# A change to a kernel

A Trainium2 kernel in Tile. Each change is traced through the code before it is run; then its result is given, and at the end why.

## The inputs

From the reference program:

~~~python
D_MODEL = 2048
BATCH = 1
SEQ = 256
DEPTH = 1
N_BRANCH = 4
BRANCH_W = 512
ML_HEADS = 4
ML_DQK = 64
ML_DV = 128
ML_CHUNK = 128
ML_CONV = 3
ATT_WINDOW = (128, 512, 2048)
ATT_DIL = (1, 4, 16)
ATT_NGROUP = 3
ATT_HEADS = 8
ATT_DH = 64
ATT_W = ATT_NGROUP * ATT_HEADS * ATT_DH
SG_CHUNK = 128
SG_GROUPS = 4
SG_DG = BRANCH_W // SG_GROUPS
POOL_WINDOWS = (2, 4, 8, 16)
POOL_DG = BRANCH_W // len(POOL_WINDOWS)
N_EGROUPS = 4
EXP_PER_GROUP = 8
N_EXPERTS = N_EGROUPS * EXP_PER_GROUP
TOP_K = 2
D_EXPERT = 512
MOE_BLOCK = 128
ALPHA = (2.0 * DEPTH) ** 0.25
BETA = (8.0 * DEPTH) ** -0.25
LN_EPS = 1e-5
NEG = -1e30
IN_SIZES = (ML_HEADS * ML_DQK, ML_HEADS * ML_DQK, ML_HEADS * ML_DV, ML_HEADS * ML_DV, 2 * 2 * ML_HEADS,
            ATT_W, ATT_W, ATT_W, BRANCH_W, BRANCH_W, BRANCH_W)
D_IN = sum(IN_SIZES)
IN_SPLITS = tuple(int(c) for c in np.cumsum(IN_SIZES)[:-1])
kernel_name = "hybrid_bidir_mlstm_dilattn_sgmlp_pool_hmoe"
_first_inputs = setup_inputs
~~~

The reference program's inputs, by name, type and shape:

~~~text
x: float32 [1, 256, 2048]
w_in: float32 [1, 2048, 7696]
ml_conv_w: float32 [1, 3, 512]
ml_gate_b: float32 [1, 2, 2, 4]
ml_norm_w: float32 [1, 512]
sg_ln_g: float32 [1, 512]
sg_ln_b: float32 [1, 512]
sg_w: float32 [1, 4, 128, 128]
sg_b: float32 [1, 4, 128]
pool_w: float32 [1, 4, 128, 128]
pool_scale: float32 [1, 512]
w_gate: float32 [1, 2048, 8192]
b_gate: float32 [1, 8192]
w_branch: float32 [1, 4, 512, 2048]
w_out: float32 [1, 2048, 2048]
ln1_g: float32 [1, 2048]
ln1_b: float32 [1, 2048]
w_router_group: float32 [1, 2048, 4]
b_router_group: float32 [1, 4]
w_router_expert: float32 [1, 2048, 32]
b_router_expert: float32 [1, 32]
w_exp_gate: float32 [1, 32, 2048, 512]
w_exp_up: float32 [1, 32, 2048, 512]
w_exp_down: float32 [1, 32, 512, 2048]
ln2_g: float32 [1, 2048]
ln2_b: float32 [1, 2048]
~~~

## The kernel

This version passes the check below. Parts that the changes do not touch are left out, as marked.

~~~python
from contextlib import ExitStack
from itertools import count
import concourse.bass as bass
import concourse.tile as tile
from concourse import mybir
from concourse.bass import ds
from concourse.masks import make_identity
from concourse._compat import with_exitstack
F32 = mybir.dt.float32
F32R = mybir.dt.float32r
I32 = mybir.dt.int32
BF = mybir.dt.bfloat16
AF = mybir.ActivationFunctionType
OP = mybir.AluOpType
AX = mybir.AxisListType.X
PSUM = bass.MemoryType.PSUM
P = 128
T = 256
D = 2048
KT = D // P
NB = 4
NE = 32
CAP = 64
DE = 512
ALPHA = 2.0 ** 0.25
EPS = 1e-5
NEG = -1e30
MQ, MV, MO, AQ, AK, AV, SU, SV, PP = 0, 512, 1024, 1552, 3088, 4624, 6160, 6672, 7184
KC = 2
RAWN, SPLN = 6, 3
IN_ORDER = [MQ, MV, MO, SU, SV, PP] + [c + 512 * g for c in (AV, AK, AQ) for g in range(3)]
MIXERS = 0, 2, 3, 1
RINGS, LATE, RESIDUAL = (5, 8, 3, 1, 1), 8, 3
TURN = (0, 5), (1, 8), (2, 1), (3, 1), (2, 2), (4, 1)
LAST = (0, 512), (512, 512), (1024, 512), (1536, 256), (1792, 256)
EARLY = 25, 40, 3
AHEAD = (0, 6, 12), (0, 6, 12), (0, 8), ()
WARM, START = 5, 40
@with_exitstack
def kernel_body(ctx: ExitStack, tc: tile.TileContext, a, out):
    nc = tc.nc
    V, S, G, PE = nc.vector, nc.scalar, nc.gpsimd, nc.tensor
    def pool(name, bufs=1, **kw):
        return ctx.enter_context(tc.tile_pool(name=name, bufs=bufs, **kw))
    loads_in_order = ExitStack()
    loads_in_order.enter_context(tc.manual_schedule(engines={mybir.EngineType.SP}))
# ... lines 47 to 50 left out
    splp = dense.enter_context(tc.tile_pool(name="splp", bufs=SPLN))
    rawp = dense.enter_context(tc.tile_pool(name="rawp", bufs=RAWN))
    bigm = dense.enter_context(tc.tile_pool(name="bigm", bufs=1))
    big = bigx.enter_context(tc.tile_pool(name="big", bufs=1))
    pacc = pool("pacc", 2, space=PSUM)
    psm = pool("psm", 4, space=PSUM)
    def big_tile(tag, dt, name):
        return big.tile([P, 4096], dt, tag=tag, name=name)
    def mid_tile(tag, dt, name):
        return bigm.tile([P, 12 * T if tag[-1] == "a" else 4 * T + 8], dt, tag=tag, name=name)
    def sm(name):
        return psm.tile([P, 512], F32, tag="sm", name=name)
    def acc2(name):
        return pacc.tile([P, 1024], F32, tag="acc", name=name)
    bg = []
    def tick():
        while bg:
            try:
                next(bg[0])
                return
            except StopIteration:
                bg.pop(0)
    def drain():
        while bg:
            tick()
    zeros = splp.tile([P, P], mybir.dt.bfloat16, tag="lo", name="zeros")
# ... lines 77 to 81 left out
    xl = big_tile("b2", F32R, "xl").rearrange("p (k t) -> p k t", k=KT)
    def split(hi, lo, src):
        S.activation(hi, src, AF.Copy)
        V.tensor_tensor(lo, src, hi.bitcast(F32), op=OP.subtract)
    def load_x(k0, n):
        r = rawp.tile([P, n, T], F32, tag="raw", name="xraw")
        nc.sync.dma_start(r, a["xT"].rearrange("(p k) t -> p k t", p=P)[:, k0:k0 + n])
        split(xh[:, k0:k0 + n], xl[:, k0:k0 + n], r)
    def load_split(view, k0, c0, xload=False):
        w = 512
        r = rawp.tile([P, KC, w], F32, tag="raw", name="wraw")
        h = splp.tile([P, KC, w], F32R, tag="hi", name="whi")
        l = splp.tile([P, KC, w], F32R, tag="lo", name="wlo")
# ... lines 95 to 100 left out
        if xload and k0 == KT - 2 * KC:
            started.append(G.tensor_copy(glob.tile([1, 1], F32, name="mark"), r[0:1, 0, 0:1]).ins)
# ... lines 103 to 121 left out
    def side_load(dst, src):
        with tc.issue_after(started[0]):
            nc.gpsimd.dma_start(dst, src)
    def next_block():
        while len(ready) < SPLN - 1:
            spec = next(blocks, None)
            if spec is None:
                break
            ready.append(load_split(*spec))
        return ready.pop(0)
# ... lines 132 to 174 left out
    ident = glob.tile([P, P], F32, name="ident")
    epsc = glob.tile([P, 1], F32, name="epsc")
    cols = glob.tile([P, 116], F32, name="cols")
# ... lines 178 to 181 left out
    wr = glob.tile([P, KT, 36], F32, name="wr")
    wrs = glob.tile([P, 2, 36], F32, name="wrs")
    g1k = glob.tile([P, KT], F32, name="g1k")
    b1k = glob.tile([P, KT], F32, name="b1k")
    rbias = glob.tile([1, 36], F32, name="rbias")
    def constants():
# ... lines 188 to 190 left out
        rows = rawp.tile([116, P], F32, tag="raw", name="rows")
# ... lines 192 to 198 left out
        pt = sm("pt_cols")
        PE.transpose(pt[:, :116], rows, ident[:116, :116])
        V.tensor_copy(cols, pt[:, :116])
    def router_constants():
# ... lines 203 to 210 left out
        ones = rawp.tile([P, P], F32, tag="raw", name="ones")
        G.memset(ones, 1.0)
        wtmp = rawp.tile([P, KT, 36], F32, tag="raw", name="wtmp")
# ... lines 214 to 219 left out
        pt = sm("pt_rs")
# ... lines 221 to 226 left out
    vap = pool_x.enter_context(tc.tile_pool(name="vap", bufs=1, side="right"))
    va = vap.tile([P, 3, 2, 512], F32, name="va")
    mixx = ExitStack()
    mix = mixx.enter_context(tc.tile_pool(name="mix", bufs=1, side="right"))
# ... lines 231 to 238 left out
    def conv_silu():
        for m in range(4):
            V.tensor_scalar(qk[:, m], qkp[:, m, 0:256], convw[:, m:m + 1], None, op0=OP.mult)
            for j in (1, 2):
                V.scalar_tensor_tensor(qk[:, m], qkp[:, m, j:j + 256], convw[:, 4 * j + m:4 * j + m + 1], qk[:, m],
                                       op0=OP.mult, op1=OP.add)
            yield
        S.activation(m5[:, 1032:2056], m5[:, 1032:2056], AF.Silu)
        V.tensor_scalar(m5[:, 1032:1544], m5[:, 1032:1544], 0.125, None, op0=OP.mult)
    NR = 64
    rt_ = lambda n: mix.tile([NR, T], F32, tag=n, name=n)
    gs = mix.tile([16, T], F32, name="gs")
    wgr = mix.tile([P, KT, 16], F32, name="wgr")
    wgs = mix.tile([P, KT, 48], F32R, name="wgs")
# ... lines 253 to 259 left out
        pg = sm("ps_gates")
# ... lines 261 to 267 left out
    acol = mix.tile([P, 2, NR], F32, name="acol")
    fcol = mix.tile([P, 2, NR], F32, name="fcol")
    def mlstm():
        zi, zf = rt_("zi"), rt_("zf")
        gb = mix.tile([NR, 2], F32, name="gb")
# ... lines 273 to 284 left out
        S.activation(e, e, AF.Exp, scale=-1.0)
        V.tensor_scalar(w, e, 1.0, None, op0=OP.add)
        yield
        S.activation(y, w, AF.Ln)
        V.tensor_scalar(w, w, 1.0, None, op0=OP.subtract)
        V.tensor_scalar(den, w, 0.0, None, op0=OP.is_equal)
        V.tensor_tensor(w, w, den, op=OP.add)
        yield
        V.tensor_tensor(y, y, den, op=OP.add)
        V.reciprocal(w, w)
        V.tensor_tensor(y, y, w, op=OP.mult)
        V.tensor_tensor(y, y, e, op=OP.mult)
        yield
        lf = den
        V.scalar_tensor_tensor(lf, zf, 0.0, y, op0=OP.min, op1=OP.subtract)
# ... lines 300 to 304 left out
        on = rt_("e")
        G.memset(on, 1.0)
        bc = rt_("w")
        V.tensor_tensor_scan(bc, on, fl2, 0.0, op0=OP.mult, op1=OP.add)
        aa = zi2
        V.tensor_tensor(aa, zi2, bc, op=OP.subtract)
        yield
        mm = rt_("y")
        V.tensor_tensor_scan(mm, aa, aa, 0.0, op0=OP.max, op1=OP.max)
        flr = rt_("fl2")
        V.tensor_tensor(flr, bc, mm, op=OP.add)
        S.activation(flr, flr, AF.Exp, scale=-1.0)
# ... lines 317 to 322 left out
        nm2 = mix.tile([P, T], F32R, name="nm2")
        twohot = mix.tile([P, NR], F32R, name="twohot")
# ... lines 325 to 333 left out
        stat = mix.tile([P, 8, 6], F32, name="stat")
        mv = mix.tile([P, 8, 2], F32, name="mv")
        sT, pT = {}, {}
        def weights(h, d):
            if d == 0:
# ... lines 339 to 343 left out
                sT[h] = mix.tile([P, 2, T], F32, tag="sT", name="sT", bufs=2)
# ... lines 345 to 348 left out
            for s in range(2):
                lo, hi = (s * P, T) if d == 0 else (0, (s + 1) * P)
                e1 = mix.tile([P, T], F32, tag="e1", name="e1", bufs=4)
# ... lines 352 to 359 left out
        def values(h, d):
# ... lines 361 to 368 left out
            for t in range(2):
                o = psn[:, t * 129:(t + 1) * 129]
                dn = mix.tile([P, 1], F32, tag="dn", name="dn", bufs=4)
# ... lines 372 to 389 left out
        rstd = mix.tile([P, 8], F32, name="rstd")
# ... lines 391 to 397 left out
        for h in range(4):
# ... lines 399 to 402 left out
            yt = mix.tile([P, T], F32, tag="yt", name="yt", bufs=2)
            V.scalar_tensor_tensor(yt, pt[:, :T], mlnw[:, h:h + 1], so[:, h], op0=OP.mult, op1=OP.mult)
            split(yh[:, 0, h], yl[:, 0, h], yt)
    sgw = mix.tile([P, 4, P], F32, name="sgw")
    sgr = {n: mix.tile([P, 512], F32, name=n) for n in ("sg_ln_g", "sg_ln_b", "sg_b")}
    def sg_constants():
        side_load(sgw, a["sg_wT"])
        for n, dst in sgr.items():
            r = rawp.tile([1, 512], F32, tag="raw", name="sgrow")
            side_load(r, a[n].rearrange("(o c) -> o c", o=1))
            G.partition_broadcast(dst, r)
            yield
    def spatial_gating():
        sstat = mix.tile([P, 2, 6], F32, name="sstat")
        smv = mix.tile([P, 2, 2], F32, name="smv")
        srs = mix.tile([P, 2], F32, name="srs")
# ... lines 419 to 429 left out
        for g in range(4):
# ... lines 431 to 433 left out
            yt = mix.tile([P, T], F32, tag="yt", name="yt", bufs=2)
# ... lines 435 to 439 left out
    pw = mix.tile([P, 4, P], F32, name="pw")
    pp = mix.tile([P, 4, 272], F32, name="pp")
    def pooling():
        ti = mix.tile([P, T], F32, name="ti")
        with tc.issue_after(started[0]):
            G.iota(ti, pattern=[[1, T]], base=0, channel_multiplier=0, allow_small_or_imprecise_dtypes=True)
        for g in range(4):
            h = 1 << g
            cnt = mix.tile([P, T], F32, tag="cnt", name="cnt")
            ct = mix.tile([P, T], F32, tag="ct", name="ct")
# ... lines 450 to 455 left out
            while w < 2 * h:
                n -= w
                nx = mix.tile([P, 272], F32, tag="win", name="win", bufs=2)
# ... lines 459 to 461 left out
            dd = mix.tile([P, T], F32, tag="ct", name="dd")
# ... lines 463 to 467 left out
            yt = mix.tile([P, T], F32, tag="yt", name="yt", bufs=2)
# ... lines 469 to 497 left out
    def v_rows(g, vT):
        for s in range(2):
            pt = sm("pt_v")
            for m in range(4):
                PE.transpose(pt[:, m * P:(m + 1) * P], vT[:, m, s * P:(s + 1) * P], ident)
            S.activation(va[:, g, s], pt, AF.Copy)
            yield
    for g in range(3):
        ps = dense_T(KT, xh, xl)
        vT = rawp.tile([P, 4, T], F32, tag="raw", name="vT")
# ... lines 508 to 513 left out
    att = attx.enter_context(tc.tile_pool(name="att", bufs=1, side="right", reuse_waits="tile"))
    jrow = att.tile([P, T], F32, name="jrow")
    nd = att.tile([P, 2, 512], F32, name="nd")
    icol = att.tile([P, 2], F32, name="icol")
    def distances():
# ... lines 519 to 521 left out
        pt = sm("pt_j")
# ... lines 523 to 527 left out
        for s in range(2):
            dist = att.tile([P, T], F32, tag="yta", name="dist", bufs=2)
# ... lines 530 to 534 left out
            dint = att.tile([P, P], I32, tag="dint", name="dint", bufs=2)
            V.tensor_copy(dint, dist[:, s * P:(s + 1) * P])
            for g, msk in ((1, 3), (2, 15)):
                o = nd[:, s, T + P * (g - 1):T + P * g]
                dm = att.tile([P, P], I32, tag="dint", name="dm", bufs=2)
                V.tensor_scalar(dm, dint, msk, None, op0=OP.bitwise_and)
                dmf = att.tile([P, P], F32, tag="sc", name="dmf", bufs=2)
# ... lines 542 to 548 left out
    qa, ka = (bigm.tile([P, 12, T], F32, tag=tag, name=nm) for tag, nm in (("m5a", "qa"), ("m6a", "ka")))
    q2 = [bigm.tile([P, 3, T], F32R, tag=tag, name="q2") for tag in ("m5b", "m6b")]
    k2 = att.tile([P, 2, 3, 2, T], F32R, name="k2")
# ... lines 552 to 561 left out
    def attention():
        sc, pT = {}, {}
        def parts(hp):
            S.activation(q2[0], qa[:, hp:12:4], AF.Copy)
            G.tensor_tensor(q2[1], qa[:, hp:12:4], q2[0].bitcast(F32), op=OP.subtract)
            for j in range(2):
                pr = slice(64 * j, 64 * j + 64)
                S.activation(k2[pr, 0, :, j], ka[pr, hp:12:4], AF.Copy)
                G.tensor_tensor(k2[pr, 1, :, j], ka[pr, hp:12:4], k2[pr, 0, :, j].bitcast(F32), op=OP.subtract)
        def scores(hp, s):
# ... lines 572 to 581 left out
            for j in range(2):
                slope = 2.0 ** (-(2 * hp + j + 1) / 3.0)
                t = att.tile([P, 512], F32, tag="sc", name="sc", bufs=2)
# ... lines 585 to 588 left out
                st = att.tile([P, 4], F32, tag="st", name="st", bufs=4)
# ... lines 590 to 594 left out
        def turn(hp, s, j):
            if s == 0:
                pT[hp, j] = att.tile([P, 2, 512], F32, tag="pT", name="pT", bufs=3)
            ptp = sm("pt_p")
            for b in range(4):
                PE.transpose(ptp[:, b * P:(b + 1) * P], sc[hp, s, j][:, b * P:(b + 1) * P], ident)
            S.activation(pT[hp, j][:, s], ptp, AF.Copy)
        def outputs(hp):
            po = sm("ps_o")
            blocks = [(0, 0, None), (0, 1, None)] + [(g, s, s) for g in (1, 2) for s in range(2)]
            for i, (g, kt, s) in enumerate(blocks):
                b = kt if g == 0 else g + 1
                for j in range(2):
                    h = 2 * hp + j
                    pr = slice(64 * j, 64 * j + 64)
                    o = po[pr, :T].rearrange("p (s q) -> p s q", s=2) if s is None else po[pr, s * P:(s + 1) * P]
                    src = pT[hp, j][:, :, b * P:(b + 1) * P] if s is None else pT[hp, j][:, s, b * P:(b + 1) * P]
                    PE.matmul(o, va[:, g, kt, 64 * h:64 * h + 64], src, start=(i == 0), stop=(i >= 4),
                              skip_group_check=True)
            yt = att.tile([P, T], F32, tag="yta", name="yta", bufs=2)
# ... lines 615 to 618 left out
        yield
        for i in range(len(units) + 1):
            if i < len(units):
                scores(*units[i])
                yield
                if i % 2 and i < 7:
                    parts(units[i][0] + 1)
            if i:
# ... lines 627 to 629 left out
                if i % 2 == 0:
                    outputs(units[i - 1][0])
                    yield
    rings, x1p, xk_p, ys_p, xe_p, hs_p, ex_p = [], [], [], [], [], [], []
    w1v = a["w_exp_gate"].rearrange("e (p k) f -> e p (k f)", p=P)
    w3v = a["w_exp_up"].rearrange("e (p k) f -> e p (k f)", p=P)
    w2v = a["w_exp_down"].rearrange("e (p k) c -> e p k c", p=P)
    def expert_loads():
        for p in range(NE // 2):
            for wv in (w1v, w3v):
                for k0 in range(0, KT, 4):
                    for j in range(2):
                        yield wv[2 * p + j][:, k0 * DE:(k0 + 4) * DE]
            if p == NE // 2 - 1:
                for c, w in LAST:
                    for j in range(2):
                        yield w2v[2 * p + j][:, :, c:c + w]
# ... lines 647 to 653 left out
    def places():
        turn = [i for i in TURN for i in [i[0]] * i[1]]
        index = (i for i in count() if i not in (15, 19, 20))
        slot = lambda i: rings[i].tile([P, 2048], F32, tag="er", name="er")
        for i in turn:
            n = next(index)
            if n == 16:
                yield 15, ys_p[0].tile([P, 2048], F32, tag="ys", name="er_ys")
            yield n, slot(i)
        for s in range(2):
            yield 19 + s, x1p[0].tile([P, D], F32, tag=f"x1{s}", name="er_x1")
        while True:
            for i in turn:
                yield next(index), slot(i)
    place = places()
    def prefetch():
        i, t = next(place)
        src = loads[i]
        nc.sync.dma_start(t if len(src.shape) == 2 else t[:, :src.shape[1] * src.shape[2]].rearrange("p (k c) -> p k c", k=src.shape[1]), src)
        loaded[i] = t
    def eload():
        while used[0] not in loaded:
            prefetch()
        used[0] += 1
        return loaded.pop(used[0] - 1)
    def early():
        for i in range(EARLY[1]):
            if i >= EARLY[0] and (i - EARLY[0]) % EARLY[2] == 0:
                prefetch()
            yield
    def quarters(t):
        return [t[:, q * 4 * T:(q + 1) * 4 * T].rearrange("p (k t) -> p k t", k=4) for q in range(t.shape[1] // (4 * T))]
    bg.append(attention())
    gat = att
    for db in range(4):
        mer = gat.tile([P, 4 * T], F32, tag="mer", name="mer")
        for i, n in enumerate(MIXERS):
            ps = dense_T(KT, xh, xl)
            sig = gat.tile([P, 4 * T], F32, tag="sig", name="sig")
            for m in range(4):
                e = n * 16 + db * 4 + m
                S.activation(sig[:, m * T:(m + 1) * T], ps[:, m * T:(m + 1) * T], AF.Sigmoid, bias=bgate[:, e:e + 1])
            if db == 0 and n == 1:
                drain()
            ps = dense_T(4, yh[:, n], yl[:, n])
            if i == 0:
                V.tensor_tensor(mer, sig, ps, op=OP.mult)
            else:
                V.tensor_tensor(sig, sig, ps, op=OP.mult)
                V.tensor_tensor(mer, mer, sig, op=OP.add)
# ... lines 704 to 707 left out
        if db == 0:
            attx.close()
            pool_x.close()
            rings.append(pool("ring_e", RINGS[0], side="right", reuse_waits="tile"))
            gatx = ExitStack()
            gat = gatx.enter_context(tc.tile_pool(name="gat", bufs=1, side="right", reuse_waits="tile"))
        if db == 2:
            bg.append(early())
    drain()
    gatx.close()
    bigx.close()
    x1p.append(pool("x1p", side="right", reuse_waits="tile"))
    rings.append(pool("ring_a", RINGS[1], side="right", reuse_waits="tile"))
    x1 = [x1p[0].tile([P, D], F32, tag=f"x1{s}", name="x1") for s in range(2)]
    def bcast_row(dst, src, row):
        nc.gpsimd.dma_start(row, src.rearrange("(o c) -> o c", o=1))
        G.partition_broadcast(dst, row)
    stat = glob.tile([P, 2, 5, 6], F32, name="lstat")
    def ln_stats(s):
        mv = glob.tile([P, 2], F32, tag="lmv", name="lmv", bufs=2)
        rs = glob.tile([P, 2], F32, tag="lrs", name="lrs", bufs=2)
        V.bn_aggr(mv, stat[:, s, 0:4])
        S.activation(rs[:, 0:1], mv[:, 1:2], AF.Sqrt, bias=epsc)
        V.reciprocal(rs[:, 0:1], rs[:, 0:1])
        V.scalar_tensor_tensor(rs[:, 1:2], mv[:, 0:1], -1.0, rs[:, 0:1], op0=OP.mult, op1=OP.mult)
        return mv, rs
    wrp = ExitStack()
    wrt = wrp.enter_context(tc.tile_pool(name="wrt", bufs=1))
    wr2 = wrt.tile([P, 12, 72], F32R, name="wr2")
    split(wr2[:, :, 0:36], wr2[:, :, 36:72], wr[:, 0:12])
    stack = glob.tile([72, 36], F32, name="stack")
    V.tensor_tensor(stack, ident[0:72, 0:36], ident[0:72, 36:72], op=OP.add)
    pl, pl2 = sm("ps_lg"), sm("ps_lg2")
    last = [None]
    def router_products(c):
        yield
        for j in range(0, 4, 2):
            pt = sm("pt_x1")
            for i in range(2):
                for s in range(2):
                    k = 4 * c + j + i
                    PE.transpose(pt[:, i * T + s * P:i * T + (s + 1) * P], x1[s][:, k * P:(k + 1) * P], ident)
            xt = rawp.tile([P, 2, 2, T], F32R, tag="raw", name="x1T")
            split(xt[:, 0], xt[:, 1], pt.rearrange("p (k t) -> p k t", k=2))
# ... lines 752 to 757 left out
        if c == 2:
            S.activation(glob.tile([P, 1], F32, tag="warm", name="warm"), stat[:, 0, 2, 1:2], AF.Sqrt, bias=epsc, scale=0.0)
            lgt = rawp.tile([72, T], F32, tag="raw", name="lgt")
            S.activation(lgt, pl2[0:72, :T], AF.Copy)
            yield
            for s in range(2):
                PE.matmul(pl[:, 36 * s:36 * s + 36], lgt[:, s * P:(s + 1) * P], stack, start=(s == 0), stop=False,
                          skip_group_check=True)
    def last_router_products(s):
        pt = sm("pt_x1")
        for i in range(4):
            PE.transpose(pt[:, i * P:(i + 1) * P], x1[s][:, (12 + i) * P:(13 + i) * P], ident)
        xt = splp.tile([P, 512], F32, tag="lo", name="x1T")
        S.activation(xt, pt, AF.Copy)
        for i in range(4):
            last[0] = PE.matmul(pl[:, 36 * s:36 * s + 36], xt[:, i * P:(i + 1) * P], wr[:, 12 + i],
                                start=False, stop=(i == 3), skip_group_check=True)
    for c in range(4):
        cc = slice(512 * c, 512 * (c + 1))
        for s in range(2):
            nc.gpsimd.dma_start(x1[s][:, cc], a["x"][s * P:(s + 1) * P, cc])
        ps = dense_N(KT, mh, ml, lambda k0: prefetch() if k0 in AHEAD[c] else None, halves=c == 3)
        for s in range(2):
            V.scalar_tensor_tensor(x1[s][:, cc], x1[s][:, cc], ALPHA, ps[s] if c == 3 else ps[:, 512 * s:512 * (s + 1)],
                                   op0=OP.mult, op1=OP.add)
            V.bn_stats(stat[:, s, c], x1[s][:, cc])
            if c == 3:
                last_router_products(s)
        if c < 3:
            bg.append(router_products(c))
    wrp.close()
    mvs, rss = zip(*(ln_stats(s) for s in range(2)))
    dense.close()
    xk_p.append(pool("xkp", reuse_waits="tile"))
    ys_p.append(pool("ysp", reuse_waits="tile"))
    rings.append(pool("ring_b", RINGS[2], reuse_waits="tile"))
    xe_p.append(pool("xep", reuse_waits="tile"))
    hs_p.append(pool("hsp", reuse_waits="tile"))
    for i, n in enumerate(RINGS[3:]):
        rings.append(pool(f"ring_c{i}", n, reuse_waits="tile"))
    rt = pool("rt", 1, reuse_waits="tile")
    ex_p.append(pool("ex", 1, reuse_waits="tile"))
    iv = rt.tile([P, NE], F32, name="iv")
    i64 = rt.tile([P, CAP], F32, name="i64")
    onesb = rt.tile([P, P], BF, name="onesb")
    upper = rt.tile([P, P], BF, name="upper")
    G.iota(iv, pattern=[[1, NE]], base=-64, channel_multiplier=0, allow_small_or_imprecise_dtypes=True)
    G.iota(i64, pattern=[[1, CAP]], base=1, channel_multiplier=0, allow_small_or_imprecise_dtypes=True)
    G.memset(onesb, 1.0)
    G.affine_select(upper, onesb, pattern=[[1, P]], compare_op=OP.is_gt, fill=0.0, base=0, channel_multiplier=-1)
    lg = rt.tile([P, 2, 36], F32, name="lg")
    for s in range(2):
        V.scalar_tensor_tensor(lg[:, s], pl[:, s * 36:(s + 1) * 36], rss[s][:, 0:1], wrs[:, 1], op0=OP.mult, op1=OP.add)
    xk = xk_p[0].tile([P, 2, KT, P], F32, name="xk")
    for k in range(0, KT, 4):
        for s in range(2):
            S.activation(xk[:, s, k:k + 4], x1[s].rearrange("p (q k) -> p k q", k=KT)[:, k:k + 4], AF.Identity,
                         bias=rss[s][:, 1:2], scale=rss[s][:, 0:1])
    r1 = lambda n: rt.tile([P, 2, 1], F32, name=n)
    def first_max(src, n, nm):
        mx, ix = r1("mx" + nm), r1("ix" + nm)
        eq = rt.tile([P, 2, n], F32, name="eq" + nm)
        V.tensor_reduce(mx, src, axis=AX, op=OP.max)
        for s in range(2):
            V.scalar_tensor_tensor(eq[:, s], src[:, s], mx[:, s], iv[:, :n], op0=OP.is_equal, op1=OP.mult)
        V.tensor_reduce(ix, eq, axis=AX, op=OP.min)
        return mx, ix
    products_in_order = ExitStack()
    products_in_order.enter_context(tc.manual_schedule(engines={mybir.EngineType.PE}))
    wrf = wr.rearrange("p k c -> p (k c)")
    junk = sm("junk")
    for i in range(WARM):
        PE.matmul(junk, wrf[:, 0:P], wrf[:, 0:512], start=True, stop=True)
    def keep_clock(t):
        PE.matmul(junk[0:2 * NE], t.rearrange("p s e -> p (s e)"), wrf[:, 0:512], start=True, stop=True)
    gmx, gix = first_max(lg[:, :, 0:4], 4, "g")
    gneg = rt.tile([P, 2, 4], F32, name="gneg")
    for s in range(2):
        V.tensor_scalar(gneg[:, s], iv[:, :4], gix[:, s], NEG, op0=OP.not_equal, op1=OP.mult)
    le = rt.tile([P, 2, NE], F32, name="le")
    V.tensor_tensor(le.rearrange("p s (g e) -> p s g e", g=4), lg[:, :, 4:36].rearrange("p s (g e) -> p s g e", g=4),
                    gneg[:, :, :, None].to_broadcast([P, 2, 4, 8]), op=OP.add)
    keep_clock(le)
    mx1, ix1 = first_max(le, NE, "a")
    oh1 = rt.tile([P, 2, NE], F32, name="oh1")
    V.tensor_tensor(oh1, iv[:, None, :].to_broadcast([P, 2, NE]), ix1.to_broadcast([P, 2, NE]), op=OP.is_equal)
    keep_clock(oh1)
    le2 = rt.tile([P, 2, NE], F32, name="le2")
    V.scalar_tensor_tensor(le2, oh1, 4.0 * NEG, le, op0=OP.mult, op1=OP.add)
    keep_clock(le2)
    mx2, ix2 = first_max(le2, NE, "b")
    asg = rt.tile([P, 2, NE], BF, name="asg")
    for s in range(2):
# ... lines 851 to 855 left out
    pos = rt.tile([P, 2, NE], F32, name="pos")
    V.scalar_tensor_tensor(pos.rearrange("p s e -> p (s e)"), pp_[:, 0:64], 1.0, asg.rearrange("p s e -> p (s e)"),
                           op0=OP.add, op1=OP.mult)
    wts = rt.tile([P, 2, NE], F32, name="wts")
    cnt = rt.tile([1, NE + 1], I32, name="cnt")
    def route_weights():
        pe4 = rt.tile([P, 2, 4], F32, name="pe4")
        V.tensor_tensor(pe4, lg[:, :, 0:4], gmx.to_broadcast([P, 2, 4]), op=OP.subtract)
        S.activation(pe4, pe4, AF.Exp)
        psel = r1("psel")
        V.tensor_reduce(psel, pe4, axis=AX, op=OP.add)
        V.reciprocal(psel, psel)
        ex, w1s, w2s = r1("ex"), r1("w1s"), r1("w2s")
        V.tensor_tensor(ex, mx2, mx1, op=OP.subtract)
        S.activation(ex, ex, AF.Exp)
        V.tensor_scalar(w1s, ex, 1.0, None, op0=OP.add)
        V.reciprocal(w1s, w1s)
        V.tensor_tensor(w2s, ex, w1s, op=OP.mult)
        V.tensor_tensor(w1s, w1s, psel, op=OP.mult)
        V.tensor_tensor(w2s, w2s, psel, op=OP.mult)
# ... lines 876 to 879 left out
        for s in range(2):
            PE.matmul(pc[:, 0:NE], onesb, asg[:, s], start=(s == 0), stop=(s == 1))
        V.tensor_copy(cnt[:, 0:NE], pc[0:1, 0:NE])
        V.tensor_reduce(cnt[:, NE:NE + 1], pc[0:1, 0:NE], axis=AX, op=OP.max)
    lnrow = wrf[0:16, 0:512]
    for j, k in enumerate(("ln1_g", "ln1_b", "ln2_g", "ln2_b")):
        nc.gpsimd.dma_start(lnrow[4 * j:4 * j + 4], a[k].rearrange("(m c) -> m c", c=512))
    def ln_row(r):
        pg = sm("ps_ln")
        PE.matmul(pg, ident[:16, r:r + 1].to_broadcast([16, P]), lnrow, start=True, stop=True)
        return pg
    gb2 = [], []
    b2 = a["ln2_b"].rearrange("(o c) -> o c", o=1)
    def ln2_scale():
        while len(loads) - 1 not in loaded:
            prefetch()
        for b in gb2:
            b.append(next(place)[1])
        nc.sync.dma_start(gb2[1][0], b2.to_broadcast([P, D]))
        for c in range(4):
            S.activation(gb2[0][0][:, 512 * c:512 * (c + 1)], ln_row(8 + c), AF.Copy)
            yield
    def residual():
        for c in range(4):
            cc = slice(512 * c, 512 * (c + 1))
            pg = ln_row(c)
            for s in range(2):
                pr = sm("ps_r")
                V.scalar_tensor_tensor(pr.rearrange("p (q k) -> p q k", k=KT),
                                       xk[:, s, :, 32 * c:32 * (c + 1)].rearrange("p k q -> p q k"), ALPHA,
                                       pg.rearrange("p (q k) -> p q k", k=KT), op0=OP.mult, op1=OP.mult)
                V.tensor_tensor(acc[s][:, cc], acc[s][:, cc], pr, op=OP.add)
            yield
            pg = ln_row(4 + c)
            for s in range(2):
                V.scalar_tensor_tensor(acc[s][:, cc], pg, ALPHA, acc[s][:, cc], op0=OP.mult, op1=OP.add)
            yield
    def affine(i, o, src, k):
        if i % 2:
            return S.activation(o, src, AF.Identity, bias=b1k[:, k:k + 1], scale=g1k[:, k:k + 1])
        return V.tensor_scalar(o, src, g1k[:, k:k + 1], b1k[:, k:k + 1], op0=OP.mult, op1=OP.add)
    def late_block(e, b):
        pcol = ex_p[0].tile([P, 2, 2], F32, tag="pcol", name="pcol")
        V.tensor_scalar(pcol[:, 0, :, None], pos[:, :, ds(e, 1)], float(b * CAP), None, op0=OP.subtract)
        V.tensor_copy(pcol[:, 1, :, None], wts[:, :, ds(e, 1)])
        oh = ex_p[0].tile([P, 2, CAP], F32, tag="oh", name="oh_l", bufs=2)
        ow = ex_p[0].tile([P, 2, CAP], F32, tag="ow", name="ow_l")
        for s in range(2):
            V.tensor_scalar(oh[:, s], i64, pcol[:, 0, s:s + 1], None, op0=OP.is_equal)
            V.tensor_scalar(ow[:, s], oh[:, s], pcol[:, 1, s:s + 1], None, op0=OP.mult)
        xe = rings[2].tile([P, KT, CAP], F32, tag="er", name="xe_l")
        for k in range(0, KT, 8):
            pd = sm("ps_dl")
            for j in range(8):
                for s in range(2):
                    PE.matmul(pd[:, j * CAP:(j + 1) * CAP], xk[:, s, k + j], oh[:, s], start=(s == 0), stop=(s == 1))
            for j in range(8):
                affine(k // 8, xe[:, k + j], pd[:, j * CAP:(j + 1) * CAP], k + j)
        gu = acc2("gu_l")
        for wv, o0 in ((w1v, 0), (w3v, 512)):
            for k0 in range(0, KT, 2):
                wt = rings[2].tile([P, 1024], F32, tag="er", name="er_l")
                nc.sync.dma_start(wt, wv[ds(e, 1), :, k0 * DE:(k0 + 2) * DE].rearrange("e p f -> (e p) f"))
                for k in range(2):
                    PE.matmul(gu[:CAP, o0:o0 + 512], xe[:, k0 + k], wt[:, k * DE:(k + 1) * DE],
                              start=(k0 + k == 0), stop=(k0 + k == KT - 1))
        hst = hs_p[0].tile([P, 2, DE], F32, tag="hs", name="hs_l")
        hs = hst[:, 0]
        S.activation(hs[:CAP], gu[:CAP, 0:512], AF.Silu)
        V.tensor_tensor(hs[:CAP], hs[:CAP], gu[:CAP, 512:1024], op=OP.mult)
        hsk = hs[:CAP].rearrange("p (f k) -> p k f", k=4)
        pt = sm("pt_l")
        for k in range(4):
            PE.transpose(pt[:, k * CAP:(k + 1) * CAP], hsk[:, k], ident[:CAP, :CAP])
        hT = hst[:, 1, :4 * CAP].rearrange("p (k c) -> p k c", k=4)
        V.tensor_copy(hT.rearrange("p k c -> p (k c)"), pt[:, :4 * CAP])
        pt = sm("pt_l2")
        for s in range(2):
            PE.transpose(pt[:CAP, s * P:(s + 1) * P], ow[:, s], ident)
        cb = ex_p[0].tile([P, 2 * P], F32, tag="cb", name="cb_l")
        V.tensor_copy(cb[:CAP], pt[:CAP, :2 * P])
        for hf in range(2):
            py = acc2("py_l")
            for k in range(4):
                wt = rings[2].tile([P, 1024], F32, tag="er", name="er_l")
                nc.sync.dma_start(wt, w2v[ds(e, 1), :, k, hf * 1024:(hf + 1) * 1024].rearrange("e p c -> (e p) c"))
                for c in range(2):
                    PE.matmul(py[:CAP, c * 512:(c + 1) * 512], hT[:, k], wt[:, c * 512:(c + 1) * 512],
                              start=(k == 0), stop=(k == 3))
            ys = rings[2].tile([P, 1024], F32, tag="er", name="ys_l")
            V.tensor_copy(ys[:CAP], py[:CAP])
            for s in range(2):
                for c in range(2):
                    pc = sm("ps_cl")
                    PE.matmul(pc, cb[:CAP, s * P:(s + 1) * P], ys[:CAP, c * 512:(c + 1) * 512], start=True, stop=True)
                    o = acc[s][:, hf * 1024 + c * 512:hf * 1024 + (c + 1) * 512]
                    V.tensor_tensor(o, o, pc, op=OP.add)
    def dispatch(p):
        oh = ex_p[0].tile([P, 2, 2, CAP], F32, tag="oh", name="oh", bufs=2)
        eg = slice(2 * p, 2 * p + 2)
        V.tensor_tensor(oh, i64[:, None, None, :].to_broadcast([P, 2, 2, CAP]),
                        pos[:, :, eg, None].to_broadcast([P, 2, 2, CAP]), op=OP.is_equal)
        xe = xe_p[0].tile([P, KT, 2, CAP], F32, tag="xe", name="xe")
        return xe, oh
    def dispatch_part(p, k):
        xe, oh = keep[p]
        pd = sm("ps_d")
        for j in range(4):
            for s in range(2):
                PE.matmul(pd[:, j * P:(j + 1) * P], xk[:, s, k + j], oh[:, s].rearrange("p e c -> p (e c)"),
                          start=(s == 0), stop=(s == 1))
        for j in range(4):
            affine(k // 4, xe[:, k + j].rearrange("p e c -> p (e c)"), pd[:, j * P:(j + 1) * P], k + j)
    def gate_up(p, beside):
        gu = acc2("gu")
        for i, o0 in enumerate((0, 512)):
            for k0 in range(0, KT, 2):
                for f in beside.get(8 * i + k0 // 2, ()):
                    f()
                xe = keep[p][0]
                if k0 % 4 == 0:
                    wt = [eload() for j in range(2)]
                for k in range(k0, k0 + 2):
                    for j in range(2):
                        PE.matmul(gu[64 * j:64 * j + 64, o0:o0 + 512], xe[:, k, j],
                                  wt[j][:, k % 4 * DE:(k % 4 + 1) * DE], start=(k == 0), stop=(k == KT - 1))
        hst = hs_p[0].tile([P, 2, DE], F32, tag="hs", name="hs")
        hs = hst[:, 0]
        S.activation(hs, gu[:, 0:512], AF.Silu)
        V.tensor_tensor(hs, hs, gu[:, 512:1024], op=OP.mult)
        return hst
    def turn_hidden(hst):
        hT = hst[:, 1].rearrange("p (k c) -> p k c", k=4)
        hsk = hst[:, 0].rearrange("p (f k) -> p k f", k=4)
        pt = sm("pt_hs")
        for k in range(4):
            PE.transpose(pt[:, k * P:(k + 1) * P], hsk[:, k], ident)
        S.activation(hT.rearrange("p k c -> p (k c)"), pt, AF.Copy)
        return hT
    def turn_places(p):
        oh = keep[p][1]
        pt = sm("pt_oh")
        ohf = [oh[:, s].rearrange("p e c -> p (e c)") for s in range(2)]
        for s in range(2):
            PE.transpose(pt[:, s * P:(s + 1) * P], ohf[s], ident)
        for s in range(2):
            PE.matmul(pt[:, 2 * P:2 * P + 2], ohf[s], wts[:, s, 2 * p:2 * p + 2], start=(s == 0), stop=(s == 1),
                      skip_group_check=True)
        cb = ex_p[0].tile([P, 2 * P], F32R, tag="cb", name="cb")
        V.tensor_copy(cb, pt[:, :2 * P])
        ws = ex_p[0].tile([P, 1], F32, tag="ws", name="ws", bufs=2)
        for j in range(2):
            V.tensor_copy(ws[64 * j:64 * j + 64], pt[64 * j:64 * j + 64, 2 * P + j:2 * P + j + 1])
        return cb, ws
    def weighed(src, ws, t):
        yh, yl = t[:, 0, 0:src.shape[1]], t[:, 1, 0:src.shape[1]]
        S.activation(yh, src, AF.Copy, scale=ws)
        V.scalar_tensor_tensor(yl, src, ws, yh.bitcast(F32), op0=OP.mult, op1=OP.subtract)
        return yh, yl
    def combine(c, ys, cb, w=512, first=False, last=False):
        pcs = []
        for s in range(2):
            pcs.append(sm("ps_c")[:, 0:w])
            for i in range(2):
                PE.matmul(pcs[s], cb[:, s * P:(s + 1) * P], ys[i], start=(i == 0), stop=(i == 1))
        for s in range(2):
            o = acc[s][:, c:c + w]
            if first:
                V.tensor_copy(o, pcs[s])
            else:
                V.tensor_tensor(o, o, pcs[s], op=OP.add)
            if last:
                V.bn_stats(stat[:, s, LAST.index((c, w))], o)
    def down(hT):
        py = [acc2("py") for hf in range(2)]
        for k in range(4):
            wt = [eload() for j in range(2)]
            for c in range(4):
                for j in range(2):
                    PE.matmul(py[c // 2][64 * j:64 * j + 64, c % 2 * 512:(c % 2 + 1) * 512], hT[:, k, 64 * j:64 * j + 64],
                              wt[j][:, c * 512:(c + 1) * 512], start=(k == 0), stop=(k == 3))
        return [py[c // 2][:, c % 2 * 512:(c % 2 + 1) * 512] for c in range(4)]
    def down_last(hT, cb, ws):
        before = None
        for i, (c, w) in enumerate(LAST):
            py = acc2("py")
            wt = [eload() for j in range(2)]
# ... lines 1067 to 1070 left out
            if before is not None:
                combine(*before, last=True)
            before = c, weighed(py[:, 0:w], ws, ys[:, i % 2]), cb, w
        combine(*before, last=True)
    NP = NE // 2
    keep = {}
    keep[0] = dispatch(0)
    pending = []
    def finish():
        combine(*pending.pop(0))
    acc = ys = None
    for p in range(NP):
        if p == LATE:
            most = nc.values_load(cnt[0:1, NE:NE + 1], min_val=0, max_val=T)
        last = p == NP - 1
        beside = {1: [finish], 2: [finish]} if p else {i: [lambda k=k: dispatch_part(0, k) for k in ks]
                                                       for i, ks in ((0, (0, 4)), (2, (8,)), (4, (12,)))}
        if p == 0:
            beside[6] = [route_weights]
        if p == RESIDUAL:
            res = residual()
            beside |= {i: [lambda: next(res)] for i in range(4, 12)}
        if last:
            scale2 = ln2_scale()
            beside |= {i: [lambda: next(scale2)] for i in (10, 12, 14, 15)}
        hst = gate_up(p, beside)
        if last:
            S.activation(glob.tile([P, 1], F32, tag="warm", name="warm2"), hst[:, 0, 0:1], AF.Sqrt, bias=epsc, scale=0.0)
            hT = turn_hidden(hst)
            cb, ws = turn_places(p)
            down_last(hT, cb, ws)
            break
        keep[p + 1] = dispatch(p + 1)
        dispatch_part(p + 1, 0)
        dispatch_part(p + 1, 4)
        hT = turn_hidden(hst)
        cb, ws = turn_places(p)
        dispatch_part(p + 1, 8)
        py = down(hT)
        if p == 0:
            ys = ys_p[0].tile([P, 2, 2, 512], F32R, tag="ys", name="ys")
            acc = [x1p[0].tile([P, D], F32, tag=f"x1{s}", name="acc") for s in range(2)]
        dispatch_part(p + 1, 12)
        for c in range(2):
            combine(512 * c, weighed(py[c], ws, ys[:, c]), cb, first=(p == 0))
        pending += [(512 * c, weighed(py[c], ws, ys[:, c - 2]), cb, 512, p == 0) for c in (2, 3)]
    products_in_order.close()
    lmv = ex_p[0].tile([P, 2, 2], F32, name="lmv")
    lrs = ex_p[0].tile([P, 2], F32, name="lrs")
    lnb = ex_p[0].tile([P, 2], F32, name="lnb")
    def ln2_stats():
        for s in range(2):
            V.bn_aggr(lmv[:, s], stat[:, s])
        S.activation(lrs, lmv[:, :, 1], AF.Sqrt, bias=epsc)
        V.reciprocal(lrs, lrs)
        V.scalar_tensor_tensor(lnb, lmv[:, :, 0], -1.0, lrs, op0=OP.mult, op1=OP.mult)
    ln2_stats()
    loads_in_order.close()
    with tc.If(most > CAP):
        with tc.For_i(0, NE) as e:
            n = nc.values_load(cnt[0:1, ds(e, 1)], min_val=0, max_val=T)
            for b in range(1, T // CAP):
                with tc.If(n > b * CAP):
                    late_block(e, b)
        for s in range(2):
            for i, (c, w) in enumerate(LAST):
                V.bn_stats(stat[:, s, i], acc[s][:, c:c + w])
        ln2_stats()
    ctx.enter_context(tc.manual_schedule(engines={mybir.EngineType.DVE, mybir.EngineType.Pool, mybir.EngineType.SP}))
    for i, pooled in ((0, 0), (1, 1), (2, 0), (5, 1), (3, 0), (4, 0), (7, 0), (6, 0)):
        s, c = divmod(i, 4)
        cc = slice(512 * c, 512 * (c + 1))
        g2, bb2 = (t[0][:, cc] for t in gb2)
        o = acc[s][:, cc]
        if pooled:
            S.activation(o, o, AF.Identity, bias=lnb[:, s:s + 1], scale=lrs[:, s:s + 1])
            G.tensor_tensor(o, o, g2, op=OP.mult)
            G.tensor_tensor(o, o, bb2, op=OP.add)
        else:
            V.scalar_tensor_tensor(o, o, lmv[:, s, 0:1], g2, op0=OP.subtract, op1=OP.mult)
            V.scalar_tensor_tensor(o, o, lrs[:, s:s + 1], bb2, op0=OP.mult, op1=OP.add)
        nc.sync.dma_start(out[s * P:(s + 1) * P, cc], o)
_SAME = ["w_in", "ml_conv_w", "ml_gate_b", "ml_norm_w", "sg_ln_g", "sg_ln_b", "sg_b", "pool_w", "pool_scale", "w_gate",
         "b_gate", "w_branch", "w_out", "ln1_g", "ln1_b", "w_router_group", "b_router_group", "w_router_expert",
         "b_router_expert", "w_exp_gate", "w_exp_up", "w_exp_down", "ln2_g", "ln2_b"]
def _layout(inputs):
    import numpy as _np
    arr = {n: _np.asarray(inputs[n])[0] for n in _SAME}
    arr["sg_b"] = arr["sg_b"].reshape(-1)
    x = _np.asarray(inputs["x"])[0]
    arr["x"] = x
    arr["xT"] = x.T
    arr["sg_wT"] = _np.asarray(inputs["sg_w"])[0].transpose(2, 0, 1)
    return {n: _np.ascontiguousarray(v) for n, v in arr.items()}
def kernel(**inputs):
    import numpy as _np
    import concourse.bacc as _bacc
    import concourse.tile as _tile
    from concourse import mybir as _mybir
    from concourse.bass_utils import run_bass_kernel_spmd as _run
    nc = _bacc.Bacc("TRN2", target_bir_lowering=False, num_devices=1)
    arrays, args = {}, {}
    for name, v in _layout(inputs).items():
        arrays[f"in_{name}_dram"] = v
        args[name] = nc.dram_tensor(f"in_{name}_dram", v.shape, _mybir.dt.from_np(v.dtype), kind="ExternalInput").ap()
    out = nc.dram_tensor("out_0_dram", (T, D), F32, kind="ExternalOutput").ap()
    with _tile.TileContext(nc, schedule_with_timeline_sim=True) as tc:
        kernel_body(tc, args, out)
    r = _run(nc, [arrays], core_ids=[0])
    return r.results[0]["out_0_dram"].reshape(1, T, D)
~~~

## The check

Each version is built for the chip and then run in the instruction-level simulator with its race detector on. The run must end, and the outputs must be finite and agree with the reference within bounds. A version can fail by a data race, a semaphore race, a deadlock, NaN or inf, wrong values, a read of memory that it has not written, or a refusal by the build. The simulator fills memory that was never written with NaN and refuses most reads of bytes that still belong to an earlier tile. Tile gives a tile its slot at its first write; tiles of one tag take their slots in the order in which the code first writes them, while other ready work may be reordered; a deadlock over slots is found when the kernel is built. The race detector takes semaphore waits and drains, with what follows from them, as order. Queue order serves between TensorE's matmuls and transposes, except in the row-tile case below; on another engine it does not order a compute instruction's write after an earlier compute instruction's read, whatever the distance. It also counts as data races, when nothing orders them, two engines on one PSUM bank and 32-partition quadrant, reads included; two matmuls from different row tiles of one tiling mode into one bank and quadrant; and two Pool instructions in which different Q7 cores both read or both write the same 16 partitions, the cores being counted from each operand's start partition. A wait on an engine's compute instruction covers its earlier compute instructions. Most reads of SBUF or PSUM bytes last written under another tensor's name are refused, padding included.

## Change 1, to the kernel above

~~~diff
--- before.py
+++ after.py
@@ -888,17 +888,22 @@
         pg = sm("ps_ln")
         PE.matmul(pg, ident[:16, r:r + 1].to_broadcast([16, P]), lnrow, start=True, stop=True)
         return pg
-    gb2 = [], []
-    b2 = a["ln2_b"].rearrange("(o c) -> o c", o=1)
     def ln2_scale():
         while len(loads) - 1 not in loaded:
             prefetch()
-        for b in gb2:
-            b.append(next(place)[1])
-        nc.sync.dma_start(gb2[1][0], b2.to_broadcast([P, D]))
+        raw, hi, g2 = (next(place)[1] for i in range(3))
+        rows2.extend([hi[0:6, :].bitcast(F32R), g2])
+        for i in range(6):
+            nc.gpsimd.dma_start(raw[i:i + 1], a["ln2_b" if i % 2 else "ln2_g"].rearrange("(o c) -> o c", o=1))
+        sel = ex_p[0].tile([8, 1], F32, name="sel")
+        V.scalar_tensor_tensor(sel, ident[0:8, 2:3], -1.0, ident[0:8, 3:4], op0=OP.mult, op1=OP.subtract)
         for c in range(4):
-            S.activation(gb2[0][0][:, 512 * c:512 * (c + 1)], ln_row(8 + c), AF.Copy)
-            yield
+            cc = slice(512 * c, 512 * (c + 1))
+            S.activation(g2[:, cc], ln_row(8 + c), AF.Copy)
+            S.activation(rows2[0][:, cc], raw[0:6, cc], AF.Copy)
+            V.scalar_tensor_tensor(rows2[0][:, cc], hi[0:6, cc], sel[0:6], raw[0:6, cc], op0=OP.mult, op1=OP.add)
+            yield
+    rows2 = []
     def residual():
         for c in range(4):
             cc = slice(512 * c, 512 * (c + 1))
@@ -922,8 +927,8 @@
         pcol = ex_p[0].tile([P, 2, 2], F32, tag="pcol", name="pcol")
         V.tensor_scalar(pcol[:, 0, :, None], pos[:, :, ds(e, 1)], float(b * CAP), None, op0=OP.subtract)
         V.tensor_copy(pcol[:, 1, :, None], wts[:, :, ds(e, 1)])
-        oh = ex_p[0].tile([P, 2, CAP], F32, tag="oh", name="oh_l", bufs=2)
-        ow = ex_p[0].tile([P, 2, CAP], F32, tag="ow", name="ow_l")
+        hst = hs_p[0].tile([P, 2, DE], F32, tag="hs", name="hs_l")
+        oh, ow = (hst[:, 1, o:o + 2 * CAP].rearrange("p (s c) -> p s c", s=2) for o in (4 * CAP, 6 * CAP))
         for s in range(2):
             V.tensor_scalar(oh[:, s], i64, pcol[:, 0, s:s + 1], None, op0=OP.is_equal)
             V.tensor_scalar(ow[:, s], oh[:, s], pcol[:, 1, s:s + 1], None, op0=OP.mult)
@@ -943,7 +948,6 @@
                 for k in range(2):
                     PE.matmul(gu[:CAP, o0:o0 + 512], xe[:, k0 + k], wt[:, k * DE:(k + 1) * DE],
                               start=(k0 + k == 0), stop=(k0 + k == KT - 1))
-        hst = hs_p[0].tile([P, 2, DE], F32, tag="hs", name="hs_l")
         hs = hst[:, 0]
         S.activation(hs[:CAP], gu[:CAP, 0:512], AF.Silu)
         V.tensor_tensor(hs[:CAP], hs[:CAP], gu[:CAP, 512:1024], op=OP.mult)
@@ -1036,6 +1040,10 @@
         S.activation(yh, src, AF.Copy, scale=ws)
         V.scalar_tensor_tensor(yl, src, ws, yh.bitcast(F32), op0=OP.mult, op1=OP.subtract)
         return yh, yl
+    def scale_last(c, w):
+        for s in range(2):
+            o = acc[s][:, c:c + w]
+            V.tensor_tensor(o, o, rows2[1][:, c:c + w], op=OP.mult)
     def combine(c, ys, cb, w=512, first=False, last=False):
         pcs = []
         for s in range(2):
@@ -1050,6 +1058,8 @@
                 V.tensor_tensor(o, o, pcs[s], op=OP.add)
             if last:
                 V.bn_stats(stat[:, s, LAST.index((c, w))], o)
+        if last and (c, w) != LAST[-1]:
+            scale_last(c, w)
     def down(hT):
         py = [acc2("py") for hf in range(2)]
         for k in range(4):
@@ -1078,12 +1088,23 @@
     pending = []
     def finish():
         combine(*pending.pop(0))
+    def late_places():
+        while pending:
+            finish()
+        with tc.If(most > CAP):
+            with tc.For_i(0, NE) as e:
+                n = nc.values_load(cnt[0:1, ds(e, 1)], min_val=0, max_val=T)
+                for b in range(1, T // CAP):
+                    with tc.If(n > b * CAP):
+                        late_block(e, b)
     acc = ys = None
     for p in range(NP):
         if p == LATE:
             most = nc.values_load(cnt[0:1, NE:NE + 1], min_val=0, max_val=T)
         last = p == NP - 1
-        beside = {1: [finish], 2: [finish]} if p else {i: [lambda k=k: dispatch_part(0, k) for k in ks]
+        if p == LATE + 2:
+            late_places()
+        beside = {i: [finish] for i in range(1, 1 + len(pending))} if p else {i: [lambda k=k: dispatch_part(0, k) for k in ks]
                                                        for i, ks in ((0, (0, 4)), (2, (8,)), (4, (12,)))}
         if p == 0:
             beside[6] = [route_weights]
@@ -1115,40 +1136,34 @@
             combine(512 * c, weighed(py[c], ws, ys[:, c]), cb, first=(p == 0))
         pending += [(512 * c, weighed(py[c], ws, ys[:, c - 2]), cb, 512, p == 0) for c in (2, 3)]
     products_in_order.close()
+    loads_in_order.close()
     lmv = ex_p[0].tile([P, 2, 2], F32, name="lmv")
     lrs = ex_p[0].tile([P, 2], F32, name="lrs")
     lnb = ex_p[0].tile([P, 2], F32, name="lnb")
-    def ln2_stats():
-        for s in range(2):
-            V.bn_aggr(lmv[:, s], stat[:, s])
-        S.activation(lrs, lmv[:, :, 1], AF.Sqrt, bias=epsc)
-        V.reciprocal(lrs, lrs)
-        V.scalar_tensor_tensor(lnb, lmv[:, :, 0], -1.0, lrs, op0=OP.mult, op1=OP.mult)
-    ln2_stats()
-    loads_in_order.close()
-    with tc.If(most > CAP):
-        with tc.For_i(0, NE) as e:
-            n = nc.values_load(cnt[0:1, ds(e, 1)], min_val=0, max_val=T)
-            for b in range(1, T // CAP):
-                with tc.If(n > b * CAP):
-                    late_block(e, b)
-        for s in range(2):
-            for i, (c, w) in enumerate(LAST):
-                V.bn_stats(stat[:, s, i], acc[s][:, c:c + w])
-        ln2_stats()
-    ctx.enter_context(tc.manual_schedule(engines={mybir.EngineType.DVE, mybir.EngineType.Pool, mybir.EngineType.SP}))
-    for i, pooled in ((0, 0), (1, 1), (2, 0), (5, 1), (3, 0), (4, 0), (7, 0), (6, 0)):
+    col = ex_p[0].tile([P, 2, 6], F32R, name="col")
+    G.memset(col.bitcast(F32), 1.0)
+    G.memset(col[:, :, 5].bitcast(F32), 0.0)
+    for s in range(2):
+        V.bn_aggr(lmv[:, s], stat[:, s])
+    S.activation(lrs, lmv[:, :, 1], AF.Sqrt, bias=epsc)
+    scale_last(*LAST[-1])
+    V.reciprocal(lrs, lrs)
+    V.scalar_tensor_tensor(lnb, lmv[:, :, 0], -1.0, lrs, op0=OP.mult, op1=OP.mult)
+    V.tensor_copy(col[:, :, 0:3:2], lnb[:, :, None].to_broadcast([P, 2, 2]))
+    V.tensor_tensor(col[:, :, 4], lnb, col[:, :, 0].bitcast(F32), op=OP.subtract)
+    pt = sm("pt_col")
+    for s in range(2):
+        PE.transpose(pt[:6, s * P:(s + 1) * P], col[:, s].bitcast(F32), ident)
+    lhs = hs_p[0].tile([P, 2 * P], F32R, tag="hs", name="lhs")
+    V.tensor_copy(lhs[:6], pt[:6, 0:2 * P])
+    ctx.enter_context(tc.manual_schedule(engines={mybir.EngineType.DVE, mybir.EngineType.SP}))
+    for i in range(8):
         s, c = divmod(i, 4)
         cc = slice(512 * c, 512 * (c + 1))
-        g2, bb2 = (t[0][:, cc] for t in gb2)
+        pg = sm("ps_b")
+        PE.matmul(pg, lhs[:6, s * P:(s + 1) * P], rows2[0][:, cc], start=True, stop=True)
         o = acc[s][:, cc]
-        if pooled:
-            S.activation(o, o, AF.Identity, bias=lnb[:, s:s + 1], scale=lrs[:, s:s + 1])
-            G.tensor_tensor(o, o, g2, op=OP.mult)
-            G.tensor_tensor(o, o, bb2, op=OP.add)
-        else:
-            V.scalar_tensor_tensor(o, o, lmv[:, s, 0:1], g2, op0=OP.subtract, op1=OP.mult)
-            V.scalar_tensor_tensor(o, o, lrs[:, s:s + 1], bb2, op0=OP.mult, op1=OP.add)
+        V.scalar_tensor_tensor(o, o, lrs[:, s:s + 1], pg, op0=OP.mult, op1=OP.add)
         nc.sync.dma_start(out[s * P:(s + 1) * P, cc], o)
 _SAME = ["w_in", "ml_conv_w", "ml_gate_b", "ml_norm_w", "sg_ln_g", "sg_ln_b", "sg_b", "pool_w", "pool_scale", "w_gate",
          "b_gate", "w_branch", "w_out", "ln1_g", "ln1_b", "w_router_group", "b_router_group", "w_router_expert",
~~~

### Trace

1. The diff, hunk by hunk.
   - `ln2_scale` takes three places (`raw, hi, g2`) instead of two, DMAs six rows into `raw` on the Pool queue, builds `sel`, and fills `g2` and `rows2[0]` (six F32R rows of `hi`).
   - `late_block` puts `oh, ow` in `hst[:, 1, 256:512]` (tag `hs`) and drops tag `ow`.
   - `scale_last` multiplies `acc` by `g2`; `combine(last=True)` calls it for all but the last chunk.
   - `late_places` moves the overflow If/For to `p == 10`; `beside` depends on `len(pending)`.
   - The tail: `col` [P,2,6], two transposes, `lhs` (tag `hs`), eight matmuls in tag `sm`, one DVE instruction per output chunk.

2. Which slots do the three places get? An ordinary pair uses 16 + 8 = 24 loads, the last 16 + 10 = 26, so there are 15*24 + 26 = 386, numbered 0 to 385. The first 21 places follow 0..20; after that the 18-long turn repeats. 386 - 21 = 365 and 365 mod 18 = 5, so 386, 387 and 388 are turn entries 5, 6, 7. All three are ring 1, with 8 slots. Its previous tiles are loads 368..375.

3. Does the third place make a cycle? Pair 15 loads 360..367 for gate, 368..375 for up; steps 8, 10, 12 and 14 take 368/369, 370/371, 372/373, 374/375. `ln2_scale` first runs at step 10, before load 370's matmuls. First writes in code order are `raw` (DMA), `g2` (ACT), `hi` (ACT). They need three ring-1 releases: 368, 369 and 370. The first two are read in steps 8 and 9. Load 370 is read in steps 10 and 11, after the call in PE order.
   PE runs `ln_row(8)` into an `sm` bank, then load 370's matmuls into `gu`, tag `acc`. Those need `xe` and DMA 370, neither of which needs `hi`. So ACT's write of `hi` waits for PE work that does not wait for that write. At step 12 `ln_row(9)` takes another of the four `sm` slots. No cycle closes.

4. Can the SP queue stall on the prefetch up to 385? Loads 381..385 are ring 0, replacing 363..367, read by step 7. Loads 376, 378 and 379 are ring 2, after 358, 360, 361; 377 follows 359 and 380 follows 362. All are read before step 10. The SP queue advances, and the six row DMAs are on Pool, which PE does not need here.

5. Is every byte of the six rows written? `raw[i:i + 1]` for i = 0..5 covers [0:6, 2048]: even rows g, odd rows b. `sel` is -ident[:,2] - ident[:,3]: -1 on rows 2 and 3, 0 on the others, written for 8 rows and read for 6. ACT writes `rows2[0]` as the F32R rounding of `raw`. DVE then writes hi*sel + raw: rows 2, 3 become raw - hi, the other rows round again to the same value. Input and output are the same tile, element for element. All inputs start at partition 0, so the quadrant hang of which the Trainium skill warns on VectorE does not arise. All four trips cover columns 0..2047 (steps 10, 12, 14, 15).

6. Does the product equal the bias? `col` starts at ones, column 5 zero. Columns 0 and 2 receive rounded `lnb`, column 4 `lnb` minus that. Against the rows: hi*g_hi + 1*b_hi + hi*g_lo + 1*b_lo + lo*g_hi + 0*b. That is lnb*g + b to about a lo*lo term. `lnb` is -mean*rstd. The tail forms (acc*g)*rstd + pg, which is g*(acc - mean)*rstd + b. The values agree.

7. Is `acc` scaled exactly once, after its statistics? In pair 15 each of the five LAST chunks goes through `combine(..., last=True)`: add, `bn_stats`, then, for four, `scale_last`. The fifth is scaled by the explicit call after `bn_aggr`. Chunks are disjoint and add to 2048. The pending c = 2, 3 additions of pair 14 come at steps 1 and 2, earlier. Columns of `g2` are all written by step 15, before `down_last`. The middle lines of `down_last` are left out, though its combine calls are printed. Tile orders the DVE read and later write of `acc`.

8. Does the moved overflow block meet live tiles? At p = 10, `pending` holds two entries; `while pending` runs both, so `cb` and `ys` of pair 9 are finished. `beside` becomes {} as `len(pending)` is 0. `keep[10]` holds `xe` in `xe_p` and `oh` in tag `oh`; the block uses neither tag now. `hs_l` follows pair 9's `hst`, whose readers are issued. Inside it, hT is columns 0:256 of plane 1, `oh` 256:384, `ow` 384:512, so nothing overlaps.

9. Are expert weights held in ring 2 across it? Early prefetches are 5 (i = 25, 28, 31, 34, 37) and AHEAD gives 3 + 3 + 2 = 8: thirteen in all. After load 12 and up to the start of pair 10, `eload` prefetches exactly the one it uses. At the start of pair 10 used is 240 and `loaded` is empty. The three ring-2 slots can therefore rotate through `xe_l`, `er_l` and `ys_l` with no later reader of an earlier tile. `most` is loaded at p = 8; `acc` exists since p = 0, and the additions precede the statistics, so the removed restatistics are not needed.

10. One novelty remains: the If and For now stand inside the manual orders of PE and SP, closed beforehand in the earlier version. The printed lines show `values_load` at p = 8 inside both; how the builder treats a branch there is not shown. Tile treats an If as one unit, and program order in the block is consistent with both queues.

11. Are the tail's operands legal? The memsets write SBUF, both from partition 0, so each core meets only its own partitions. The transposes take [128, 6] F32 into PSUM [6, 128]; DVE copies it as F32R to `lhs[:6]`, both halves, before the matmuls. `hs` is free once `down_last` has read hT. Each matmul has K = 6, N = 512 fp32, one bank per `sm` tile. The final DVE instruction has one PSUM input and two SBUF inputs at partition 0, so the skill's limit of one PSUM tensor is kept. Pool's only tail work, the memsets, stands before the manual order and is left to Tile's dependencies.

12. Space barely moves: `ow` (512 bytes per partition) leaves, `sel` and `col` are a few dozen bytes.

13. Weighing: the riskiest new access is `hi` in the slot of load 370, released only after the call; PE's independent `gu` matmuls close it. The forecast is a pass, the residual doubt being the branch inside manual order.

Verdict before the run: it passes the check (chance of passing: 77 in 100).

### Result

The version passed the check. It also gave the right result on a Trainium2 chip.

## Why change 1 passed

A near version deadlocked:

~~~text
DeadlockException: Deadlock detected!
Tile oh_l_13351 (needed by I-13320, BassTileConditionalBlock from kernel.py::1095) is waiting for a slot of tag 'oh' of pool 'ex' (bufs=2); only 1 of that tag's slots is held (by oh_13159), but this control-flow block can't start until as many are free as its body uses.
If the tiles on a line above must be live at the same time, raise bufs= for their tag or give some of them another tag.
  line 1193, in kernel: with _tile.TileContext(nc, schedule_with_timeline_sim=True) as tc:
~~~

From that version to this one:

~~~diff
--- before.py
+++ after.py
@@ -928,6 +928,6 @@
         V.tensor_scalar(pcol[:, 0, :, None], pos[:, :, ds(e, 1)], float(b * CAP), None, op0=OP.subtract)
         V.tensor_copy(pcol[:, 1, :, None], wts[:, :, ds(e, 1)])
-        oh = ex_p[0].tile([P, 2, CAP], F32, tag="oh", name="oh_l", bufs=2)
-        ow = ex_p[0].tile([P, 2, CAP], F32, tag="ow", name="ow_l")
+        hst = hs_p[0].tile([P, 2, DE], F32, tag="hs", name="hs_l")
+        oh, ow = (hst[:, 1, o:o + 2 * CAP].rearrange("p (s c) -> p s c", s=2) for o in (4 * CAP, 6 * CAP))
         for s in range(2):
             V.tensor_scalar(oh[:, s], i64, pcol[:, 0, s:s + 1], None, op0=OP.is_equal)
@@ -949,5 +949,4 @@
                     PE.matmul(gu[:CAP, o0:o0 + 512], xe[:, k0 + k], wt[:, k * DE:(k + 1) * DE],
                               start=(k0 + k == 0), stop=(k0 + k == KT - 1))
-        hst = hs_p[0].tile([P, 2, DE], F32, tag="hs", name="hs_l")
         hs = hst[:, 0]
         S.activation(hs[:CAP], gu[:CAP, 0:512], AF.Silu)
~~~

The place most easily broken is the overflow block's new position. Called at `p == LATE + 2`, it runs while `keep[10]` is live: `dispatch(10)` was called in pair 9, and its `oh` is read later by `turn_places(10)`. Tag `oh` of pool `ex` has `bufs=2`.

The near version still took `oh_l` from that tag, once in each of the three `late_block` calls (`b` = 1, 2, 3). Its message says one slot is held, by `oh_13159` (by the printed code pair 10's `oh`, the only one still to be read after the block), and that the control-flow block cannot start "until as many are free as its body uses". The holder is released only by work after the block, so the build finds a deadlock. That rule comes from the message.

This version takes no `oh` slot inside the block: `oh, ow = (hst[:, 1, o:o + 2 * CAP]...` puts both in columns 256:384 and 384:512 of plane 1 of the `hs` tile, clear of `hT` in columns 0:256. Pair 9's `hst` has its last reader, the `down` of pair 9, before the block, so the `hs` slot can come free. The block's `cb` slot is likewise freeable because `while pending: finish()` runs pair 9's remaining combines first. In the kernel before the change the block stood after the last pair, when no dispatched `oh` awaited a later reader.

The trace in hindsight. The forecast was right. Step 8 decided it: `keep[10]` holds an `oh`, and "the block uses neither tag now"; it did not state the message's rule, that this block can't start until as many of tag `oh`'s slots are free as its body uses. Step 13 ranked the slot for `hi` as the riskiest access, while the near run failed at tag `oh`. Step 3's "Load 370 is read in steps 10 and 11" holds: `k0 % 4 == 0` at step 10 loads 370 and 371, both read in steps 10 and 11. The recounted 386 loads, thirteen early loads and 24 per pair hold too. The pass settles step 10's doubt about a branch inside the manual order. Steps 2 and 4 took the ring order from `TURN` and `places`, which are printed; the end of `expert_loads` and the setup of `loads` are left out.

To carry over. When a conditional block is moved into a loop, list each tag its body uses and check that every slot it needs can be free before the block starts, counting tiles whose last reader comes after it.
